# A change to a kernel

A Trainium2 kernel in raw Bass. Each change is traced through the code before it is run; then its result is given, and at the end why.

## The inputs

From the reference program:

~~~python
D_MODEL = 1024
BATCH = 1
SEQ = 1024
DEPTH = 2
N_MIXERS = 2
N_ATTN_LAYERS = (DEPTH + 1) // 2
N_MLSTM_LAYERS = DEPTH // 2
ATTN_HEADS = 16
ATTN_HEAD_DIM = D_MODEL // ATTN_HEADS
DILATION_PATTERNS = ((128, 1), (512, 4), (2048, 16))
N_GROUPS = len(DILATION_PATTERNS)
ATTN_GROUP_WIDTH = ATTN_HEADS * ATTN_HEAD_DIM
ATTN_IN_WIDTH = 3 * N_GROUPS * ATTN_GROUP_WIDTH
REL_BUCKETS = 32
REL_MAX_DISTANCE = 2048
MLSTM_HEADS = 4
MLSTM_V_DIM = D_MODEL // MLSTM_HEADS
MLSTM_QK_DIM = MLSTM_V_DIM // 2
MLSTM_CHUNK = 64
CONV_WIDTH = 4
MLSTM_QK_WIDTH = 2 * MLSTM_HEADS * MLSTM_QK_DIM
MLSTM_VW = MLSTM_HEADS * MLSTM_V_DIM
MLSTM_IN_WIDTH = MLSTM_QK_WIDTH + MLSTM_VW + D_MODEL + 2 * MLSTM_HEADS
D_FF = 4 * D_MODEL
EPS = 1e-6
kernel_name = "hybrid_dilated_attn_mlstm_trunk"
_drawn_inputs = setup_inputs
def setup_inputs(seed: int = 0) -> dict:
    key = jax.random.key(seed)
    ks = jax.random.split(key, 20)
    f32 = jnp.float32
    res_scale = (2.0 * DEPTH) ** -0.5
    nrm = lambda k, shape, sc: jax.random.normal(k, shape, f32) * sc
    f_bias = jnp.linspace(3.0, 6.0, MLSTM_HEADS, dtype=f32)
    gate_bias = jnp.concatenate([
        nrm(ks[9], (N_MLSTM_LAYERS, MLSTM_HEADS), 0.1),
        f_bias[None] + nrm(ks[10], (N_MLSTM_LAYERS, MLSTM_HEADS), 0.1)], axis=-1)
    return {
        "x": nrm(ks[0], (BATCH, SEQ, D_MODEL), 1.0),
        "mixer_norm": 1.0 + nrm(ks[1], (DEPTH, D_MODEL), 0.02),
        "mlp_norm": 1.0 + nrm(ks[2], (DEPTH, D_MODEL), 0.02),
        "rel_bias": nrm(ks[3], (REL_BUCKETS, N_GROUPS, ATTN_HEADS), 0.5),
        "attn_w_in": nrm(ks[4], (N_ATTN_LAYERS, D_MODEL, ATTN_IN_WIDTH), D_MODEL ** -0.5),
        "attn_q_gain": 1.0 + nrm(ks[5], (N_ATTN_LAYERS, N_GROUPS, ATTN_HEAD_DIM), 0.02),
        "attn_k_gain": 1.0 + nrm(ks[6], (N_ATTN_LAYERS, N_GROUPS, ATTN_HEAD_DIM), 0.02),
        "attn_w_out": nrm(ks[7], (N_ATTN_LAYERS, ATTN_GROUP_WIDTH, D_MODEL), ATTN_GROUP_WIDTH ** -0.5 * res_scale),
        "mlstm_w_in": nrm(ks[8], (N_MLSTM_LAYERS, D_MODEL, MLSTM_IN_WIDTH), D_MODEL ** -0.5),
        "mlstm_gate_bias": gate_bias,
        "mlstm_conv_w": nrm(ks[11], (N_MLSTM_LAYERS, CONV_WIDTH, MLSTM_QK_WIDTH), CONV_WIDTH ** -0.5),
        "mlstm_conv_b": nrm(ks[12], (N_MLSTM_LAYERS, MLSTM_QK_WIDTH), 0.02),
        "mlstm_out_gain": 1.0 + nrm(ks[13], (N_MLSTM_LAYERS, MLSTM_HEADS, MLSTM_V_DIM), 0.02),
        "mlstm_w_out": nrm(ks[14], (N_MLSTM_LAYERS, MLSTM_VW, D_MODEL), MLSTM_VW ** -0.5 * res_scale),
        "mlp_w_in": nrm(ks[15], (DEPTH, D_MODEL, D_FF), D_MODEL ** -0.5),
        "mlp_w_out": nrm(ks[16], (DEPTH, D_FF, D_MODEL), D_FF ** -0.5 * res_scale),
    }
def setup_inputs(seed=0):
    import zlib
    import numpy as np
    out = dict(_drawn_inputs(seed))
    spreads = {}
    factors = {'mixer_norm': 7.587,
     'mlp_norm': 3.364,
     'attn_q_gain': 8.0,
     'attn_k_gain': 8.0,
     'mlstm_conv_b': 200.0,
     'mlstm_out_gain': 186.36}
    for name, (base, spread) in spreads.items():
        noise = np.random.default_rng([zlib.crc32(name.encode()), seed]).standard_normal(out[name].shape)
        drawn = base * np.exp(spread * noise) if base else spread * noise
        out[name] = __import__('jax').numpy.asarray(drawn.astype(out[name].dtype))
    for name, factor in factors.items():
        out[name] = (out[name] * factor).astype(out[name].dtype)
    return out
~~~

## The kernel

This version passes the check below. Parts that the changes do not touch are left out, as marked.

~~~python
import math
from contextlib import ExitStack, contextmanager
import numpy as np
import concourse.bass as bass
from concourse import mybir
F32 = mybir.dt.float32
F32R = mybir.dt.float32r
ALU = mybir.AluOpType
ACT = mybir.ActivationFunctionType
AX = mybir.AxisListType
P = 128
DM = 1024
SEQ = 1024
KT = DM // P
TT = SEQ // P
HALF = 512
# ... lines 17 to 20 left out
HD = DM // HEADS
PAIRS = HEADS // 2
SECTIONS = PAIRS * NG
# ... lines 24 to 27 left out
MH = 4
DK = 128
DV = 256
CHUNKS = SEQ // P
# ... lines 32 to 48 left out
def split_matmul(pe, out, a_hi, a_lo, b_hi, b_lo, first, last):
    pe.matmul(out, a_hi, b_hi, start=first, stop=False)
    pe.matmul(out, a_hi, b_lo, start=False, stop=False)
    return pe.matmul(out, a_lo, b_hi, start=False, stop=last)
# ... lines 53 to 77 left out
def phase_semaphores(nc, prefix, earlier=()):
    made = list(earlier)
    def sem(name):
        made.append(nc.alloc_semaphore(name=prefix + name))
        return made[-1]
    yield sem
    nc.clear_and_free_semaphores(made)
    nc.all_engine_barrier()
# ... lines 86 to 92 left out
EARLY = KT // 2
# ... lines 94 to 96 left out
        sb = lambda n, s: ctx.enter_context(nc.sbuf_tensor(n, s, F32))
# ... lines 98 to 103 left out
        sb = lambda n, s, d=F32: ctx.enter_context(nc.sbuf_tensor(n, s, d, side="right"))
        self.w1 = sb("w1_hi", [P, KT, W3], F32R), sb("w1_lo", [P, KT, W3], F32R)
        self.raw = sb("raw", [P, 4, W3])
# ... lines 107 to 109 left out
        sb = lambda n, s, d: ctx.enter_context(nc.sbuf_tensor(n, s, d))
        self.w0 = sb("w0_hi", [P, KT, W3], F32R), sb("w0_lo", [P, KT, W3], F32R)
class FirstProjection:
    def __init__(self, nc, ctx, x_dram, xT, w_out, mlp_gain, mixer_gain):
        sb = lambda n, s, d=F32: ctx.enter_context(nc.sbuf_tensor(f"first_{n}", s, d))
        self.x_dram, self.xT, self.mlp_gain, self.mixer_gain = x_dram, xT, mlp_gain, mixer_gain
        self.sems = []
        self.stream = WeightStream(nc, ctx, self.sem_of(nc), "first", [w_out[n] for n in range(KT)])
        self.w7_hi, self.w7_lo = sb("w7_hi", [P, EARLY, P], F32R), sb("w7_lo", [P, EARLY, P], F32R)
        self.gain = sb("gain", [P, 2, KT])
        sb("gain_pad", [P, 112])
        self.w7_hi_done, self.w7_lo_done = self.sem_of(nc)("w7_hi_done"), self.sem_of(nc)("w7_lo_done")
    def sem_of(self, nc):
        def sem(name):
            self.sems.append(nc.alloc_semaphore(name="first_" + name))
            return self.sems[-1]
        return sem
    def load(self, sp, n):
        if 2 <= n < EARLY + 2:
            sp.wait_ge(self.w7_lo_done, n - 1)
        self.stream.load(sp, n)
    def high(self, act, n):
        raw = self.stream.raw[:, n % 2, (KT - 1) * P:KT * P]
        act.wait_ge(self.stream.raw_in[n % 2], 16 * (n // 2 + 1))
        act.copy(self.w7_hi[:, n, :], raw).then_inc(self.w7_hi_done, 1)
        act.copy(self.stream.hi[:, n % 2, :], self.stream.raw[:, n % 2, :]).then_inc(self.stream.hi_done, 1)
    def low(self, pool, n):
        raw = self.stream.raw[:, n % 2, (KT - 1) * P:KT * P]
        pool.wait_ge(self.w7_hi_done, n + 1)
        pool.tensor_tensor(self.w7_lo[:, n, :], raw, self.w7_hi[:, n, :].bitcast(F32), ALU.subtract).then_inc(self.w7_lo_done, 1)
        self.stream.low(pool, n)
def attention_phase(nc, ones, ident, buffers, first, banks, total, norm_gain, hT_hi, hT_lo, x_dram, x_rows, rel_bias, onehot, wqkv,
                    q_gain, k_gain, bias_dram, yT_dram):
    with ExitStack() as ctx:
        sb = lambda n, s, d=F32: ctx.enter_context(nc.sbuf_tensor(n, s, d))
        sem = ctx.enter_context(phase_semaphores(nc, "at_"))
        raw, sq, v_out = buffers.raw, buffers.sq, buffers.v_out
        w_hi, w_lo = (buffers.w0[0], buffers.w1[0]), (buffers.w0[1], buffers.w1[1])
# ... lines 148 to 184 left out
        part = sb("part", [64, NG, 2, 16])
        den = sb("den", [64, 2, 16])
        share = sb("share", [64, NG, 2, 16])
        ps_qk, ps_t, ps_s, ps_p, ps_o = banks[0:2], banks[3], banks[4:6], banks[6], banks[7]
        ps_bias = [ps_p, ps_o, ps_s[0]]
        stat_dram = nc.dram_tensor("stat_dram", [NG, 2, 2, SEQ], F32, kind="Internal").ap()
        v_dram = nc.dram_tensor("v_dram", [2, SEQ, P], F32, kind="Internal").ap()
# ... lines 192 to 198 left out
        squared, reduced, rs_done, qkn_done = sem("squared"), sem("reduced"), sem("rs_done"), sem("qkn_done")
# ... lines 200 to 217 left out
        y_in, y_hi_done, y_lo_done = [sem(f"y_in{k}") for k in range(KT - 1)], sem("y_hi_done"), sem("y_lo_done")
        piece_used, x_kept, gain_in = sem("piece_used"), sem("x_kept"), sem("gain_in")
        y_hi, y_lo = hT_hi, hT_lo
        block = ctx.enter_context(nc.Block())
# ... lines 222 to 383 left out
        def _(pe):
            def step(st, j):
                N = st
                T = TT * N + j
                U = T - TT
# ... lines 389 to 529 left out
        def _(act):
# ... lines 531 to 547 left out
            def step(st, j):
                N = st
                T = TT * N + j
                U = T - TT
# ... lines 552 to 655 left out
        def _(dve):
# ... lines 657 to 680 left out
            def step(st, j):
                N = st
                T = TT * N + j
                U = T - TT
# ... lines 685 to 845 left out
        def _(pool):
# ... lines 847 to 859 left out
            def step(st, j):
                N = st
                T = TT * N + j
                U = T - TT
# ... lines 864 to 882 left out
                if st == SECTIONS + 1 and j == 3:
                    first.low(pool, 2)
                if st == LAST_SUPER and j == 0:
                    first.low(pool, 3)
# ... lines 887 to 897 stand in the diff
        if n >= self.RAW:
            sp.wait_ge(self.lo_done, n - self.RAW + 1)
        sp.dma_start(self.raw[:, n % self.RAW, :], self.pieces[n]).then_inc(self.raw_in[n % self.RAW], 16)
    def high(self, act, n):
        if n >= len(self.pieces):
            return
        act.wait_ge(self.raw_in[n % self.RAW], 16 * (n // self.RAW + 1))
        if n >= self.begun + 2:
            done, value = self.done_at(n - 2)
            act.wait_ge(done, value)
        act.copy(self.hi[:, n % 2, :], self.raw[:, n % self.RAW, :]).then_inc(self.hi_done, 1)
    def low(self, pool, n):
        pool.wait_ge(self.hi_done, n + 1)
        pool.tensor_tensor(self.lo[:, n % 2, :], self.raw[:, n % self.RAW, :], self.hi[:, n % 2, :].bitcast(F32),
                           ALU.subtract).then_inc(self.lo_done, 1)
    def ready(self, pe, n):
        pe.wait_ge(self.lo_done, n + 1)
    def block(self, n, k):
        cols = slice(k * P, (k + 1) * P)
        return self.hi[:, n % 2, cols], self.lo[:, n % 2, cols]
    def row(self, n, kk):
        cols = slice(kk * HALF, (kk + 1) * HALF)
        return self.hi[:, n % 2, cols], self.lo[:, n % 2, cols]
CONV = 4
LINE_PAD = 24
PAD_COLS = SEQ + 56
QK_PIECES = 2 * MH
VO_CHUNKS = 4
VO_PIECES = 4 * VO_CHUNKS
# ... lines 927 to 932 stand in the diff
class CellPlan:
    def __init__(self, nc, ctx):
        sb = lambda n, s, d=F32: ctx.enter_context(nc.sbuf_tensor(f"plan_{n}", s, d))
        per_head = lambda n, d=F32: sb(n, [P, CHUNKS, MH], d)
        self.a, self.inter, self.floor = per_head("a"), per_head("inter"), per_head("floor")
        self.decay, self.key_w = per_head("decay"), per_head("key_w")
        self.row_hi, self.row_lo = per_head("row_hi", F32R), per_head("row_lo", F32R)
# ... lines 940 to 946 stand in the diff
        self.qk, self.v1, self.gates, self.plan, self.og_dram = qk, v1, gates, plan, og_dram
        self.gate_w, self.gate_bias, self.conv_w, self.conv_b = gate_w, gate_bias, conv_w, conv_b
        self.sig = sb("sig", [P, 2, HALF])
        self.a_turned, self.run_turned, self.top_turned = (sb(n, [CH, P]) for n in ("a_turned", "run_turned", "top_turned"))
        self.size, self.low, self.log_f = per_head("size"), per_head("low"), per_head("log_f")
# ... lines 952 to 955 left out
        self.upto, self.below = sb("upto", [P, P]), sb("below", [P, P])
# ... lines 957 to 961 left out
        self.cw = sb("cw", [P, QK_PIECES, CONV])
# ... lines 963 to 977 stand in the diff
            self.junk = sb("junk", [P, DV])
            self.r_den, self.sums = sb("r_den", [P, 2, MH]), sb("sums", [P, 2, MH])
            self.rms, self.factor, self.minus_half = sb("rms", [P, MH]), sb("factor", [P, MH]), sb("minus_half", [P, MH])
            sb("small_pad", [P, CELL_SMALL_PAD])
            self.W = sb("W", [P, 2, MH, P])
# ... lines 983 to 991 stand in the diff
        self.kw = rstd[:].rearrange("p (c h s) -> p c h s", c=2, h=MH)
# ... lines 993 to 999 stand in the diff
        self.kw_done, self.within, self.from_state, self.grown = sem("mc_kw_done"), sem("mc_within"), sem("mc_from_state"), sem("mc_grown")
# ... lines 1001 to 1009 stand in the diff
            sp.dma_start(self.og[:, c % 2, :], self.og_dram[c]).then_inc(self.og_in[c % 2], 16)
    def gpsimd(self, pool, products_done, products):
# ... lines 1012 to 1027 left out
        for c in range(CHUNKS + 1):
            if c + 3 < CHUNKS:
                if c >= 2:
                    pool.wait_ge(self.y_done, MH * (c - 1))
# ... lines 1032 to 1037 stand in the diff
                    pool.wait_ge(self.factored, c - 1)
                pool.tensor_tensor(self.rms[:], self.sums[:, (c - 1) % 2], self.minus_half[:], ALU.pow).then_inc(self.root, 1)
    def scalar(self, act):
# ... lines 1041 to 1047 left out
        def carry(c, h):
# ... lines 1049 to 1052 left out
            act.activation(self.carried[:, n % 2, :], self.ps_st[n % 2][:, 0:VW], ACT.Copy,
                           scale=self.plan.inter[:, c, h:h + 1]).then_inc(self.carried_done, 1)
        def square_sum(c, h):
# ... lines 1056 to 1060 left out
                act.wait_ge(self.summed, MH * c + h)
            act.activation(self.junk[:], self.num[:, c % 3, h, 0:DV], ACT.Square, scale=self.r_den[:, c % 2, h:h + 1],
# ... lines 1063 to 1070 stand in the diff
        key_weights(0, range(MH))
        key_weights(1, range(MH))
        for c in range(CHUNKS):
# ... lines 1074 to 1086 left out
            if c + 2 < CHUNKS:
                key_weights(c + 2, range(2, MH))
            if c >= 1:
# ... lines 1090 to 1095 stand in the diff
            keep_y(c, 0)
            keep_y(c, 1)
    def vector(self, dve):
# ... lines 1099 to 1111 left out
        def head(c, h):
            n = MH * c + h
            dve.wait_ge(self.carried_done, n + 1)
            dve.wait_ge(self.within, n + 1)
            if c >= 3:
                dve.wait_ge(self.y_done, n - 3 * MH + 1)
            dve.tensor_tensor(self.num[:, c % 3, h, :], self.ps_in[n % 2][:, 0:VW], self.carried[:, n % 2, :], ALU.add)\
                .then_inc(self.num_done, 1)
            dve.wait_ge(self.grown, n + 1)
            if c >= 1:
                dve.wait_ge(self.state_done, n - MH + 1)
            dve.scalar_tensor_tensor(self.state[:, h, :], self.state[:, h, :], self.plan.decay[:, c, h:h + 1], self.ps_d[:, 0:VW],
                                     ALU.mult, ALU.add).then_inc(self.state_done, 1)
# ... lines 1125 to 1138 left out
        def factors(c):
# ... lines 1140 to 1142 left out
            dve.tensor_tensor(self.factor[:], self.r_den[:, c % 2], self.rms[:], ALU.mult).then_inc(self.factored, 1)
        def outputs(c, heads):
            dve.wait_ge(self.factored, c + 1)
            dve.wait_ge(self.og_in[c % 2], 16 * (c // 2 + 1))
            for h in heads:
                if c >= 1:
# ... lines 1149 to 1154 stand in the diff
            weigh_keys(c)
        for c in range(CHUNKS):
            head(c, 0)
            if c >= 2:
                factors(c - 2)
                outputs(c - 2, (0, 1))
            head(c, 1)
# ... lines 1162 to 1167 stand in the diff
                weigh_scores(c + 2)
            if c >= 1:
# ... lines 1170 to 1180 stand in the diff
            if c >= 2:
                pe.wait_ge(self.W_done, c)
# ... lines 1183 to 1185 left out
            pe.matmul(self.ps_row[c][:], self.plan.ones[:], flat(self.spread_lo[:, c % 2]), start=False, stop=True).then_inc(self.rows_mm, 1)
        def scores(c):
            cols = slice(c * P, (c + 1) * P)
# ... lines 1189 to 1192 left out
            for h in range(MH):
                mm = pe.matmul(self.ps_s[:, h * P:(h + 1) * P], self.qk[:, MH + h, cols], self.qk[:, h, cols], start=True, stop=True)
            mm.then_inc(self.scored, 1)
        def keys(c):
# ... lines 1197 to 1204 stand in the diff
        def head(c, h):
            n = MH * c + h
            if n >= 2:
                pe.wait_ge(self.carried_done, n - 1)
            if c >= 1:
                pe.wait_ge(self.state_done, n - MH + 1)
            pe.matmul(self.ps_st[n % 2][:, 0:VW], self.qk[:, h, c * P:(c + 1) * P], self.state[:, h, :], start=True, stop=True)\
                .then_inc(self.from_state, 1)
            pe.wait_ge(self.W_done, c + 1)
            if n >= 2:
                pe.wait_ge(self.num_done, n - 1)
            else:
                pe.wait_ge(self.E_done, MH * (n + 1))
            pe.matmul(self.ps_in[n % 2][:, 0:VW], self.W[:, c % 2, h, :], self.v1[:, c, h, :], start=True, stop=True).then_inc(self.within, 1)
            pe.wait_ge(self.kw_done, c + 1)
            if n >= 1:
                pe.wait_ge(self.state_done, n)
# ... lines 1222 to 1234 stand in the diff
        bank_read(1)
# ... lines 1236 to 1238 left out
        bank_read(3)
# ... lines 1240 to 1279 stand in the diff
            for q in range(2 * KT):
# ... lines 1281 to 1302 left out
        for key in order:
            user_before[key] = users.get(bank_of[key])
# ... lines 1305 to 1311 stand in the diff
            return read_place[key] + 1
        def piece_done(n):
# ... lines 1314 to 1321 left out
            if v % 4 == 3:
                return tile_mm, TT * (v // 4 + 1)
            return product, len(order) + 3 * (v // 4) + v % 4 + 1
        pieces = [w_out[n] for n in range(KT)]
# ... lines 1326 to 1350 stand in the diff
        if mixes:
            cell.begin(sem, banks, total, rstd)
        block = ctx.enter_context(nc.Block())
# ... lines 1354 to 1361 left out
        def wait_h(pe, stage, k, half):
            m = 2 * k + half
            pe.wait_ge(h_lo_done, 2 * KT * stage + (m if stage else outs.index(m)) + 1)
        @block.sync
        def _(sp):
            def store_gates(c):
# ... lines 1368 to 1381 stand in the diff
                    sp.dma_start(mix.cb[:], mix.conv_b).then_inc(small_in, 16)
                    sp.dma_start(mix.g_raw[:], mix.gate_w).then_inc(small_in, 16)
# ... lines 1384 to 1389 stand in the diff
                store_gates(VO_CHUNKS - 1)
                for i in range(OG_SLOTS):
                    sp.wait_ge(og_out[i], 16 * len(range(i, TT * VO_CHUNKS // 2, OG_SLOTS)))
                cell.sync(sp)
            if out_dram is not None:
                for m in range(2 * KT):
                    d, half = final_output(1, m)
                    sp.wait_ge(freed, read(final_key(1, m)))
                    sp.dma_start(out_dram[d][:, half_cols(half)], xT[:, d, half_cols(half)]).then_inc(stored, 16)
# ... lines 1399 to 1405 stand in the diff
                stream.low(pool, MIX0 + 1)
                pool.wait_ge(freed, read(("mlp", FCH - 1, 2 * KT - 1, 1)))
                pool.memset(mix.padded[:, :, 0:CONV - 1], 0.0).then_inc(zeroed, 1)
                pool.memset(mix.v1[:, :, :, DV:VW], 1.0).then_inc(zeroed, 1)
                pool.memset(mix.upto[:], 1.0).then_inc(const_set, 1)
                pool.memset(mix.below[:], 0.0).then_inc(const_set, 1)
# ... lines 1412 to 1425 left out
        def _(act):
            def final_tile(stage, m):
                d, half = final_output(stage, m)
                cols = half_cols(half)
                count = 2 * KT * stage + m
                act.wait_ge(freed, read(final_key(stage, m)))
                act.activation(hT_hi[:, d, cols], xT[:, d, cols], ACT.Copy, scale=gain[:, stage, d:d + 1]).then_inc(h_hi_done, 1)
                if count >= 2:
                    act.wait_ge(x_summed, count - 1)
                act.activation(squares[:, m % 2], xT[:, d, cols], ACT.Square).then_inc(x_squared, 1)
# ... lines 1436 to 1442 left out
            if begun:
                stream.high(act, EARLY)
                stream.high(act, EARLY + 1)
                for m, i in enumerate(outs):
                    if i > PROJECTED and i % 2 == 1:
# ... lines 1448 to 1467 stand in the diff
                        if half == 1 and n > MLP0:
                            stream.high(act, n + 2)
                        if q < KT:
                            m = 2 * KT * c + 2 * q + half
                            act.wait_ge(freed, read(("mlp", c, q, half)))
                            act.activation(hid_hi[:, q, half_cols(half)], positive[:, half, :], ACT.Square).then_inc(hid_hi_done, 1)
# ... lines 1474 to 1520 left out
        def _(dve):
# ... lines 1522 to 1543 left out
            def sum_tile(stage, m):
                d, half = final_output(stage, m)
                cols = half_cols(half)
# ... lines 1547 to 1549 left out
                dve.scalar_tensor_tensor(hT_lo[:, d, cols], xT[:, d, cols], gain[:, stage, d:d + 1],
                                         hT_hi[:, d, cols].bitcast(F32), ALU.mult, ALU.subtract).then_inc(h_lo_done, 1)
                dve.wait_ge(x_squared, count + 1)
                if d == 0:
                    dve.tensor_copy(total[:, cols], squares[:, m % 2]).then_inc(x_summed, 1)
                else:
# ... lines 1556 to 1566 stand in the diff
                if m >= 1:
                    sum_tile(0, m - 1)
            sum_tile(0, 2 * KT - 1)
            for c in range(FCH):
                for q in range(2 * KT):
                    if c == 0 and q == 0:
                        factors(0)
                    for half in range(2):
                        key = ("mlp", c, q, half)
                        cols = half_cols(half)
# ... lines 1577 to 1699 left out
            for m in range(TT * VO_CHUNKS // 2):
                c, t = divmod(m, TT)
                dve.wait_ge(tile_mm, m + 1)
# ... lines 1703 to 1708 stand in the diff
        def _(pe):
            def means(stage):
                pe.wait_ge(x_summed, 2 * KT * (stage + 1))
                for half in range(2):
                    key = ("mean", stage, half)
                    wait_bank(pe, key)
                    pe.matmul(bank(key)[:], ones[:], total[:, half_cols(half)], start=True, stop=True).then_inc(product, 1)
                if stage == 1:
                    key = ("mean", 1, 2)
                    wait_bank(pe, key)
                    for t in range(TT):
# ... lines 1720 to 1725 stand in the diff
                if begun and i < PROJECTED:
# ... lines 1727 to 1738 stand in the diff
            for c in range(FCH):
# ... lines 1740 to 1841 left out
def trunk(nc, xT_in, x_rows, mixer_gain, mlp_gain, rel_bias, onehot, wqkv, q_gain, k_gain, attn_wo, qk_pieces, vo_pieces,
# ... lines 1843 to 1845 left out
    og_dram = nc.dram_tensor("og_dram", [TT, P, DM], F32, kind="Internal").ap()
    with ExitStack() as ctx:
        ones = ctx.enter_context(nc.sbuf_tensor("ones", [P, P], F32))
        ident = ctx.enter_context(nc.sbuf_tensor("ident", [P, P], F32))
        ctx.enter_context(nc.sbuf_tensor("line_pad", [P, LINE_PAD], F32, side="right"))
        total = ctx.enter_context(nc.sbuf_tensor("total", [P, SEQ], F32, side="right"))
# ... lines 1852 to 1854 left out
        xT = ctx.enter_context(nc.sbuf_tensor("xT", [P, KT, SEQ], F32, side="right"))
        with ExitStack() as cell:
            gates = cell.enter_context(nc.sbuf_tensor("mlstm_gates", [P, TT, 2 * MH], F32))
            with ExitStack() as early:
# ... lines 1859 to 1870 stand in the diff
                banks = [dense.enter_context(nc.psum_tensor(n, [P, HALF], F32))
                         for n in ("ps_qk0", "ps_qk1", "ps_free", "ps_t", "ps_s0", "ps_s1", "ps_p", "ps_o")]
                attention_phase(nc, ones, ident, buffers, first, banks, total, mixer_gain[0], hid[0], hid[1], xT_in, x_rows, rel_bias, onehot,
                                wqkv, q_gain, k_gain, bias_dram, yT_dram)
# ... lines 1875 to 1890 stand in the diff
           mlstm_gate_bias, mlstm_conv_w, mlstm_conv_b, mlstm_out_gain, mlstm_w_out, mlp_w_in, mlp_w_out):
# ... lines 1892 to 1894 left out
    lay = np.ascontiguousarray
    w_in = mlstm_w_in[0]
    per_tile = lambda v: lay(v.reshape(-1, KT, P).transpose(0, 2, 1))
    arrays = {
# ... lines 1899 to 1901 left out
        "mlp_gain": per_tile(mlp_norm),
# ... lines 1903 to 1908 left out
        "qk_pieces": stationary_pieces(w_in[:, :DM]),
        "vo_pieces": lay(w_in[:, DM:3 * DM].reshape(4, 2, P, VO_CHUNKS, HALF).transpose(3, 0, 2, 1, 4)).reshape(VO_PIECES, P, DM),
        "gate_w": lay(w_in[:, 3 * DM:].reshape(KT, P, 2 * MH).transpose(1, 0, 2)),
# ... lines 1912 to 1918 stand in the diff
    }
# ... lines 1920 to 1926 left out
~~~

## The check

Each version is built for the chip and then run in the instruction-level simulator with its race detector on. The run must end, and the outputs must be finite and agree with the reference within bounds. A version can fail by a data race, a semaphore race, a deadlock, NaN or inf, wrong values, a read of memory that it has not written, or a refusal by the build. The simulator fills memory that was never written with NaN and refuses most reads of bytes that still belong to an earlier tile.

## Change 1, to the kernel above

~~~diff
--- before.py
+++ after.py
@@ -887,11 +887,11 @@
             run_supersteps(step)
 class WeightStream:
     RAW = 2
-    def __init__(self, nc, ctx, sem, name, pieces, done_at=None, begun=0):
-        self.pieces, self.done_at, self.begun = pieces, done_at, begun
-        self.raw = ctx.enter_context(nc.sbuf_tensor(f"{name}_raw", [P, self.RAW, DM], F32))
-        self.hi = ctx.enter_context(nc.sbuf_tensor(f"{name}_w_hi", [P, 2, DM], F32R))
-        self.lo = ctx.enter_context(nc.sbuf_tensor(f"{name}_w_lo", [P, 2, DM], F32R))
+    def __init__(self, nc, ctx, sem, name, pieces, side="left"):
+        self.pieces, self.done_at, self.begun = pieces, None, 0
+        self.raw = ctx.enter_context(nc.sbuf_tensor(f"{name}_raw", [P, self.RAW, DM], F32, side=side))
+        self.hi = ctx.enter_context(nc.sbuf_tensor(f"{name}_w_hi", [P, 2, DM], F32R, side=side))
+        self.lo = ctx.enter_context(nc.sbuf_tensor(f"{name}_w_lo", [P, 2, DM], F32R, side=side))
         self.raw_in = [sem(f"raw_in{i}") for i in range(self.RAW)]
         self.hi_done, self.lo_done = sem("w_hi_done"), sem("w_lo_done")
     def load(self, sp, n):
@@ -927,6 +927,7 @@
 VW = DV + 1
 OG_SLOTS = 6
 CELL_HOLD = 4480
+SECOND_GAP = 1920
 CELL_SMALL_PAD = 192
 def half_cols(half):
     return slice(half * HALF, (half + 1) * HALF)
@@ -940,7 +941,7 @@
         self.mask = sb("mask", [P, MH, P], F32R)
         self.ones, self.ident = sb("ones", [P, P], F32R), sb("ident", [P, P], F32R)
 class Mixer:
-    def __init__(self, nc, ctx, qk, v1, gates, plan, og_dram, gate_w, gate_bias, conv_w, conv_b):
+    def __init__(self, nc, ctx, qk, v1, gates, plan, og_dram, gate_w, gate_bias, conv_w, conv_b, out_gain):
         sb = lambda n, s, d=F32: ctx.enter_context(nc.sbuf_tensor(f"mi_{n}", s, d))
         per_head = lambda n: sb(n, [P, CHUNKS, MH])
         CH = CHUNKS * MH
@@ -963,15 +964,50 @@
         self.cb = sb("cb", [P, QK_PIECES])
         self.rcol = sb("rcol", [P, TT])
         self.gT = self.sig[0:2 * MH].rearrange("p a c -> p (a c)")
+        self.out_gain = out_gain
         self.og_slot = [self.sig[:, i, :] for i in range(2)]
         self.og_slot += [self.padded[:, i // 2, (i % 2) * HALF:(i % 2 + 1) * HALF] for i in range(4)]
         sb("pad", [P, 80])
+class SecondProjection:
+    SKIPPED = (0, 2)
+    def __init__(self, nc, w_out, mlp_gain):
+        self.mlp_gain = mlp_gain
+        self.sems = []
+        with ExitStack() as below:
+            right = lambda n, s, d=F32: below.enter_context(nc.sbuf_tensor(f"second_{n}", s, d, side="right"))
+            self.rstd = right("rstd", [P, SEQ])
+            self.hid_lo = right("hid_lo", [P, KT, SEQ], F32R)
+            right("hold", [P, 2 * SEQ])
+            self.stream = WeightStream(nc, below, self.sem_of(nc), "second", [w_out[n] for n in range(KT)], "right")
+        with ExitStack() as below:
+            left = lambda n, s, d=F32: below.enter_context(nc.sbuf_tensor(f"second_{n}", s, d))
+            self.hid_hi = left("hid_hi", [P, KT, SEQ], F32R)
+            self.hT_hi, self.hT_lo = left("hT_hi", [P, KT, SEQ], F32R), left("hT_lo", [P, KT, SEQ], F32R)
+            self.positive, self.squared = left("positive", [P, 2, HALF]), left("squared", [P, HALF])
+            self.squares = left("squares", [P, 2, HALF])
+            left("gap", [P, SECOND_GAP])
+            self.gain = left("gain", [P, 2, KT])
+        self.hid = self.hid_hi, self.hid_lo, self.positive, self.squared, self.squares
+        self.product, self.gain_in = self.sem_of(nc)("product"), self.sem_of(nc)("gain_in")
+    def sem_of(self, nc):
+        def sem(name):
+            self.sems.append(nc.alloc_semaphore(name="second_" + name))
+            return self.sems[-1]
+        return sem
+    def load_gain(self, sp):
+        sp.dma_start(self.gain[:, 0, :], self.mlp_gain).then_inc(self.gain_in, 16)
+    def project(self, pe, out, n, ks):
+        for k in ks:
+            w_hi, w_lo = self.stream.block(n, k)
+            mm = split_matmul(pe, out[:], w_hi, w_lo, self.hid_hi[:, k, 0:HALF], self.hid_lo[:, k, 0:HALF], k == 0, k == KT - 1)
+        return mm
 class MlstmCell:
-    def __init__(self, nc, ident, plan, qk, v1, og_dram):
-        self.ident, self.plan, self.qk, self.v1, self.og_dram = ident, plan, qk, v1, og_dram
+    def __init__(self, nc, ident, plan, qk, v1, og_dram, second):
+        self.ident, self.plan, self.qk, self.v1, self.og_dram, self.second = ident, plan, qk, v1, og_dram, second
         with ExitStack() as below:
             sb = lambda n, s, d=F32: below.enter_context(nc.sbuf_tensor(f"mc_{n}", s, d))
-            sb("hold", [P, CELL_HOLD])
+            sb("hold", [P, CELL_HOLD - 2 * DM])
+            self.og = sb("og", [P, 2, DM])
             self.spread_hi, self.spread_lo = sb("spread_hi", [P, 2, MH, P], F32R), sb("spread_lo", [P, 2, MH, P], F32R)
             self.num = sb("num", [P, 3, MH, VW])
             self.carried = sb("carried", [P, 2, VW])
@@ -983,9 +1019,7 @@
             self.y = sb("y", [P, DM])
         with ExitStack() as below:
             sb = lambda n, s: below.enter_context(nc.sbuf_tensor(f"mc_{n}", s, F32, side="right"))
-            sb("right_hold", [P, SEQ])
-            self.yT = sb("yT", [P, KT, SEQ])
-            self.og = sb("og", [P, 2, DM])
+            sb("right_hold", [P, (KT + 1) * SEQ])
             self.state = sb("state", [P, MH, VW])
     def begin(self, sem, banks, total, rstd):
         self.E = total[:].rearrange("p (c h s) -> p c h s", c=2, h=MH)
@@ -993,7 +1027,6 @@
         self.ps_in, self.ps_s, self.ps_k, self.ps_w = [banks[0], banks[3]], banks[1], banks[2], banks[4]
         self.ps_st, self.ps_d = [banks[5], banks[6]], banks[7]
         self.ps_row = [self.ps_in[0], self.ps_in[1]] + [self.ps_s] * (CHUNKS - 2)
-        self.ps_y = [self.ps_w, self.ps_k]
         self.og_in = [sem(f"mc_og_in{i}") for i in range(2)]
         self.built, self.spread_done, self.rows_mm = sem("mc_built"), sem("mc_spread_done"), sem("mc_rows_mm")
         self.E_done, self.scored, self.k_turned, self.W_done = sem("mc_E_done"), sem("mc_scored"), sem("mc_k_turned"), sem("mc_W_done")
@@ -1001,9 +1034,18 @@
         self.carried_done, self.num_done, self.state_done = sem("mc_carried_done"), sem("mc_num_done"), sem("mc_state_done")
         self.den_step, self.meaned, self.factored = sem("mc_den_step"), sem("mc_meaned"), sem("mc_factored")
         self.table, self.summed, self.root = sem("mc_table"), sem("mc_summed"), sem("mc_root")
-        self.y_done, self.y_turned, self.y_kept = sem("mc_y_done"), sem("mc_y_turned"), sem("mc_y_kept")
+        self.y_done, self.y_turned, self.y_kept, self.y_split = sem("mc_y_done"), sem("mc_y_turned"), sem("mc_y_kept"), sem("mc_y_split")
+    def ps_y(self, c, part):
+        return self.ps_k if part and c >= CHUNKS - 2 else self.ps_w
     def sync(self, sp):
         for c in range(CHUNKS):
+            if c == 2:
+                self.second.stream.load(sp, 0)
+                self.second.stream.load(sp, 1)
+                self.second.load_gain(sp)
+            if c == 5:
+                self.second.stream.load(sp, 2)
+                self.second.stream.load(sp, 3)
             if c >= 2:
                 sp.wait_ge(self.og_in[c % 2], 16 * (c // 2))
                 sp.wait_ge(self.y_done, MH * (c - 1))
@@ -1032,6 +1074,8 @@
                 else:
                     pool.wait_ge(self.num_done, MH * c + 2)
                 spread(c + 3)
+            if c < 2:
+                self.second.stream.low(pool, c)
             if c >= 1:
                 pool.wait_ge(self.meaned, c)
                 if c >= 2:
@@ -1063,8 +1107,8 @@
                            accum_out=self.sums[:, c % 2, h:h + 1]).then_inc(self.summed, 1)
         def keep_y(c, part):
             act.wait_ge(self.y_turned, 2 * c + part + 1)
-            act.copy(self.yT[:, 4 * part:4 * part + 4, c * P:(c + 1) * P],
-                     self.ps_y[part][:].rearrange("p (k t) -> p k t", k=4)).then_inc(self.y_kept, 1)
+            act.copy(self.second.hid_hi[:, 4 * part:4 * part + 4, c * P:(c + 1) * P],
+                     self.ps_y(c, part)[:].rearrange("p (k t) -> p k t", k=4)).then_inc(self.y_kept, 1)
         act.activation(self.junk[:, 0:1], self.plan.inter[:, 0, 0:1], ACT.Exp).then_inc(self.table, 1)
         act.wait_ge(self.table, 1)
         act.wait_ge(self.built, 3)
@@ -1090,6 +1134,8 @@
                 square_sum(c - 1, 3)
             if c >= 2:
                 keep_y(c - 2, 1)
+            else:
+                self.second.stream.high(act, c)
         for h in range(MH):
             square_sum(CHUNKS - 1, h)
         for c in range(CHUNKS - 2, CHUNKS):
@@ -1149,6 +1195,11 @@
                     dve.wait_ge(self.y_turned, 2 * c - 1 + h // 2)
                 dve.scalar_tensor_tensor(self.y[:, h * DV:(h + 1) * DV], self.num[:, c % 3, h, 0:DV], self.factor[:, h:h + 1],
                                          self.og[:, c % 2, h * DV:(h + 1) * DV], ALU.mult, ALU.mult).then_inc(self.y_done, 1)
+        def split_y(c, part):
+            dve.wait_ge(self.y_kept, 2 * c + part + 1)
+            rows, cols = slice(4 * part, 4 * part + 4), slice(c * P, (c + 1) * P)
+            dve.tensor_tensor(self.second.hid_lo[:, rows, cols], self.ps_y(c, part)[:].rearrange("p (k t) -> p k t", k=4),
+                              self.second.hid_hi[:, rows, cols].bitcast(F32), ALU.subtract).then_inc(self.y_split, 1)
         dve.wait_ge(self.built, 3)
         for c in range(2):
             weigh_scores(c)
@@ -1162,6 +1213,8 @@
             if c >= 2:
                 outputs(c - 2, (2, 3))
             head(c, 2)
+            if c >= 2:
+                split_y(c - 2, 0)
             head(c, 3)
             denominators(c)
             if c + 2 < CHUNKS:
@@ -1170,11 +1223,16 @@
                 mean_squares(c - 1)
             if c + 2 < CHUNKS:
                 weigh_keys(c + 2)
+            if c >= 2:
+                split_y(c - 2, 1)
         factors(CHUNKS - 2)
         outputs(CHUNKS - 2, range(MH))
         mean_squares(CHUNKS - 1)
         factors(CHUNKS - 1)
         outputs(CHUNKS - 1, range(MH))
+        for c in range(CHUNKS - 2, CHUNKS):
+            split_y(c, 0)
+            split_y(c, 1)
     def tensor(self, pe, bank_read):
         def rows(c):
             pe.wait_ge(self.spread_done, c + 1)
@@ -1197,8 +1255,6 @@
             cols = slice(c * P, (c + 1) * P)
             if c >= 1:
                 pe.wait_ge(self.kw_done, c)
-            if c >= 4:
-                pe.wait_ge(self.y_kept, 2 * (c - 4) + 2)
             for h in range(MH):
                 mm = pe.transpose(self.ps_k[:, h * P:(h + 1) * P], self.qk[:, MH + h, cols], self.ident[:])
             mm.then_inc(self.k_turned, 1)
@@ -1222,13 +1278,15 @@
             pe.matmul(self.ps_d[:, 0:VW], self.kw[:, c % 2, h, :], self.v1[:, c, h, :], start=True, stop=True).then_inc(self.grown, 1)
         def turn_y(c, part):
             pe.wait_ge(self.y_done, MH * c + 2 * part + 2)
-            if part == 1:
-                pe.wait_ge(self.kw_done, min(c + 4, CHUNKS))
-            if c:
-                pe.wait_ge(self.y_kept, 2 * (c - 1) + part + 1)
+            if part and c == CHUNKS - 2:
+                pe.wait_ge(self.kw_done, CHUNKS)
+            elif part and c == CHUNKS - 1:
+                pe.wait_ge(self.y_split, 2 * c)
+            elif c or part:
+                pe.wait_ge(self.y_split, 2 * c + part - (c == CHUNKS - 1))
             for j in range(4):
                 f = 4 * part + j
-                mm = pe.transpose(self.ps_y[part][:, j * P:(j + 1) * P], self.y[:, f * P:(f + 1) * P], self.ident[:])
+                mm = pe.transpose(self.ps_y(c, part)[:, j * P:(j + 1) * P], self.y[:, f * P:(f + 1) * P], self.ident[:])
             mm.then_inc(self.y_turned, 1)
         bank_read(0)
         rows(0)
@@ -1240,40 +1298,51 @@
         rows(1)
         pe.wait_ge(self.built, 3)
         bank_read(7)
-        for c in range(CHUNKS + 2):
+        for c in range(CHUNKS):
             if c + 1 < CHUNKS:
                 scores(c + 1)
                 keys(c + 1)
-            if c < CHUNKS:
-                head(c, 0)
+            head(c, 0)
             if c + 2 < CHUNKS:
                 rows(c + 2)
-            if c < CHUNKS:
-                head(c, 1)
+            head(c, 1)
             if c >= 2:
                 turn_y(c - 2, 0)
-            if c < CHUNKS:
-                head(c, 2)
-                head(c, 3)
+            head(c, 2)
+            head(c, 3)
             if c >= 2:
                 turn_y(c - 2, 1)
+        second = self.second
+        pe.wait_ge(self.y_split, CHUNKS)
+        second.stream.ready(pe, 0)
+        pe.wait_ge(self.W_done, CHUNKS)
+        second.project(pe, self.ps_s, 0, range(KT)).then_inc(second.product, 1)
+        turn_y(CHUNKS - 2, 0)
+        turn_y(CHUNKS - 2, 1)
+        second.stream.ready(pe, 1)
+        pe.wait_ge(self.num_done, MH * CHUNKS)
+        second.project(pe, self.ps_in[0], 1, range(KT // 2))
+        turn_y(CHUNKS - 1, 0)
+        turn_y(CHUNKS - 1, 1)
+        second.project(pe, self.ps_in[0], 1, range(KT // 2, KT)).then_inc(second.product, 1)
 def hidden_buffers(nc, ctx, name):
     sb = lambda n, s, d=F32: ctx.enter_context(nc.sbuf_tensor(f"{name}_{n}", s, d))
     return (sb("hid_hi", [P, KT, SEQ], F32R), sb("hid_lo", [P, KT, SEQ], F32R), sb("positive", [P, 2, HALF]),
             sb("squared", [P, HALF]), sb("squares", [P, 2, HALF]))
-def dense_block(nc, name, xT, total, rstd, ones, ident, hT_hi, hT_lo, hid, w_out, yT, first, banks, y_gain,
+def dense_block(nc, name, xT, total, rstd, ones, ident, hT_hi, hT_lo, hid, w_out, first, second, banks,
                 w1, w2, mlp_gain, vo_qk_pieces, mix, cell, out_dram):
     with ExitStack() as ctx:
         sb = lambda n, s, d=F32: ctx.enter_context(nc.sbuf_tensor(f"{name}_{n}", s, d))
         begun = first is not None
-        sem = ctx.enter_context(phase_semaphores(nc, f"{name}_", first.sems if begun else ()))
+        lead = first if begun else second
+        sem = ctx.enter_context(phase_semaphores(nc, f"{name}_", lead.sems))
         mixes = mix is not None
         plan = mix.plan if mixes else None
         CH = CHUNKS * MH
         flat = lambda t: t[:].rearrange("p c h -> p (c h)")
         MLP0 = KT
         MIX0 = KT + 2 * KT * FCH
-        outs = (0, 1, 2, 3, 8, 4, 9, 5, 10, 6, 11, 7, 12, 13, 14, 15) if begun else tuple(range(2 * KT))
+        outs = (0, 1, 2, 3, 8, 4, 9, 5, 10, 6, 11, 7, 12, 13, 14, 15) if begun else (0, 2, 1, 3) + tuple(range(4, 2 * KT))
         order = [("out", i // 2, i % 2) for i in outs]
         reads = list(order)
         for c in range(FCH):
@@ -1305,7 +1374,8 @@
             users[bank_of[key]] = key
         read_place = {key: i for i, key in enumerate(reads)}
         last_key = order[-1]
-        product, freed, tile_mm = sem("product"), sem("freed"), sem("tile_mm")
+        product = sem("product") if begun else second.product
+        freed, tile_mm = sem("freed"), sem("tile_mm")
         def produced(key):
             return place[key] + 1
         def read(key):
@@ -1326,25 +1396,20 @@
         pieces += [w1[c, q] if q < KT else w2[c, q - KT] for c in range(FCH) for q in range(2 * KT)]
         pieces += vo_qk_pieces
         hid_hi, hid_lo, positive, squared, squares = hid
+        stream, gain, ps = lead.stream, lead.gain, banks
+        stream.pieces, stream.done_at = pieces, piece_done
         if begun:
-            stream, gain, ps = first.stream, first.gain, banks
-            stream.pieces, stream.done_at, stream.begun = pieces, piece_done, EARLY
-        else:
-            stream = WeightStream(nc, ctx, sem, name, pieces, piece_done)
-            gain = sb("gain", [P, 2, KT])
-            y_gain_sb = sb("y_gain", [P, KT])
-            ps = [ctx.enter_context(nc.psum_tensor(f"{name}_ps{i}", [P, HALF], F32)) for i in range(8)]
+            stream.begun = EARLY
+        gain_in = sem("gain_in") if begun else second.gain_in
         def bank(key):
             return ps[bank_of[key]]
-        gain_in = sem("gain_in")
-        y_hi_done, y_lo_done = sem("y_hi_done"), sem("y_lo_done")
         x_squared, x_summed, h_hi_done, h_lo_done = sem("x_squared"), sem("x_summed"), sem("h_hi_done"), sem("h_lo_done")
         root_done, rstd_done = sem("root_done"), sem("rstd_done")
         hid_squared, hid_hi_done, hid_lo_done = sem("hid_squared"), sem("hid_hi_done"), sem("hid_lo_done")
         stored = sem("stored")
         small_in, zeroed, g_hi_done, g_lo_done = sem("small_in"), sem("zeroed"), sem("g_hi_done"), sem("g_lo_done")
         conved, silu_done, q_scaled = sem("conved"), sem("silu_done"), sem("q_scaled")
-        v_done, sig_done = sem("v_done"), sem("sig_done")
+        v_done, sig_done, out_gain_in, gained = sem("v_done"), sem("sig_done"), sem("out_gain_in"), sem("gained")
         const_set, gate_size, gate_lut, log_f_done = sem("const_set"), sem("gate_size"), sem("gate_lut"), sem("log_f_done")
         a_done, run_done, chain, plan_ready, plan_exps = sem("a_done"), sem("run_done"), sem("chain"), sem("plan_ready"), sem("plan_exps")
         og_out = [sem(f"og_out{i}") for i in range(OG_SLOTS)] if mixes else None
@@ -1368,14 +1433,9 @@
                 for t in range(TT):
                     m = TT * (c - VO_CHUNKS // 2) + t
                     slot = m % OG_SLOTS
-                    sp.wait_ge(sig_done, m + 1)
+                    sp.wait_ge(gained, m + 1)
                     sp.dma_start(mix.og_dram[t, :, half_cols(c - VO_CHUNKS // 2)], mix.og_slot[slot]).then_inc(og_out[slot], 16)
-            if not begun:
-                stream.load(sp, 0)
-                sp.dma_start(gain[:, 0, :], mlp_gain).then_inc(gain_in, 16)
-                sp.dma_start(y_gain_sb[:], y_gain).then_inc(gain_in, 16)
-                stream.load(sp, 1)
-            for n in range(EARLY + 2 if begun else 2, len(pieces)):
+            for n in range(EARLY + 2 if begun else 4, len(pieces)):
                 if mixes and n == MIX0 - 2:
                     sp.wait_ge(product, produced(("mlp", FCH - 1, KT - 1, 1)))
                     sp.dma_start(mix.cw[:], mix.conv_w).then_inc(small_in, 16)
@@ -1384,6 +1444,9 @@
                     sp.dma_start(mix.gb[:], mix.gate_bias.to_broadcast([P, 2 * MH])).then_inc(small_in, 16)
                 stream.load(sp, n)
                 v = n - MIX0 - QK_PIECES
+                if v == 2:
+                    sp.wait_ge(silu_done, 1)
+                    sp.dma_start(cell.y[:], mix.out_gain.to_broadcast([P, DM])).then_inc(out_gain_in, 16)
                 if v % 4 == 1 and VO_CHUNKS // 2 < v // 4 < VO_CHUNKS:
                     store_gates(v // 4 - 1)
             if mixes:
@@ -1399,7 +1462,7 @@
                 sp.wait_ge(stored, 16 * 2 * KT)
         @block.gpsimd
         def _(pool):
-            for n in range(EARLY if begun else 0, MIX0):
+            for n in range(EARLY if begun else 2, MIX0):
                 stream.low(pool, n)
             if mixes:
                 stream.low(pool, MIX0)
@@ -1448,20 +1511,15 @@
                         stream.high(act, i // 2 + 2)
                     final_tile(0, m)
             else:
-                stream.high(act, 0)
-                act.wait_ge(gain_in, 32)
-                for k in range(KT):
-                    act.activation(hid_hi[:, k, :], yT[:, k, :], ACT.Copy, scale=y_gain_sb[:, k:k + 1]).then_inc(y_hi_done, 1)
-                for n in range(KT):
-                    stream.high(act, n + 1)
-                    for half in range(2):
-                        final_tile(0, 2 * n + half)
+                act.wait_ge(gain_in, 16)
+                for m, i in enumerate(outs):
+                    if i % 2 == 1:
+                        stream.high(act, i // 2 + 2)
+                    final_tile(0, m)
             for c in range(FCH):
                 for q in range(2 * KT):
                     n = MLP0 + 2 * KT * c + q
                     if c == 0 and q == 0:
-                        if not begun:
-                            stream.high(act, n + 1)
                         roots(0)
                         stream.high(act, n + 2)
                     for half in range(2):
@@ -1556,11 +1614,7 @@
                     dve.wait_ge(x_summed, count if again else count - 1)
                     dve.tensor_tensor(total[:, cols], total[:, cols], squares[:, m % 2], ALU.add).then_inc(x_summed, 1)
             if not begun:
-                dve.wait_ge(gain_in, 32)
-                for k in range(KT):
-                    dve.wait_ge(y_hi_done, k + 1)
-                    dve.scalar_tensor_tensor(hid_lo[:, k, :], yT[:, k, :], y_gain_sb[:, k:k + 1], hid_hi[:, k, :].bitcast(F32),
-                                             ALU.mult, ALU.subtract).then_inc(y_lo_done, 1)
+                dve.wait_ge(gain_in, 16)
             for m in range(2 * KT):
                 d, half = final_output(0, m)
                 add_to_x(("out", d, half), d, half, None)
@@ -1703,6 +1757,11 @@
                 dve.tensor_scalar(mix.v1[:, t, 2 * c:2 * c + 2, 0:DV], ps[t][:].rearrange("p (h d) -> p h d", d=DV),
                                   mix.rcol[:, t:t + 1], None, ALU.mult).then_inc(v_done, 1)
             dve.wait_ge(v_done, TT * VO_CHUNKS // 2)
+            dve.wait_ge(out_gain_in, 16)
+            for m in range(TT * VO_CHUNKS // 2):
+                slot = mix.og_slot[m % OG_SLOTS]
+                dve.wait_ge(sig_done, m + 1)
+                dve.tensor_tensor(slot, slot, cell.y[:, half_cols(m // TT)], ALU.mult).then_inc(gained, 1)
             dve.wait_ge(plan_exps, 4)
             cell.vector(dve)
         @block.tensor
@@ -1720,6 +1779,8 @@
                         mm = pe.matmul(bank(key)[:, t:t + 1], total[:, t * P:(t + 1) * P], ones[:, 0:1], start=True, stop=True)
                     mm.then_inc(product, 1)
             for i in outs:
+                if not begun and i in second.SKIPPED:
+                    continue
                 n, half = divmod(i, 2)
                 key = ("out", n, half)
                 cols = half_cols(half)
@@ -1727,12 +1788,10 @@
                     mm = split_matmul(pe, bank(key)[:], first.w7_hi[:, n, :], first.w7_lo[:, n, :],
                                       hid_hi[:, KT - 1, cols], hid_lo[:, KT - 1, cols], False, True)
                 else:
-                    if half == 0:
+                    if half == 0 or not begun:
                         stream.ready(pe, n)
                     wait_bank(pe, key)
                     for k in range(KT):
-                        if not begun and i == 0:
-                            pe.wait_ge(y_lo_done, k + 1)
                         w_hi, w_lo = stream.block(n, k)
                         mm = split_matmul(pe, bank(key)[:], w_hi, w_lo, hid_hi[:, k, cols], hid_lo[:, k, cols], k == 0, k == KT - 1)
                 mm.then_inc(product, 1)
@@ -1859,12 +1918,13 @@
                 hid = hidden_buffers(nc, early, "first")
             with ExitStack() as below:
                 buffers.below_first(nc, below)
+            second = SecondProjection(nc, mlstm_wo, mlp_gain[1])
             qk = cell.enter_context(nc.sbuf_tensor("mlstm_qk", [P, QK_PIECES, SEQ], F32))
             v1 = cell.enter_context(nc.sbuf_tensor("mlstm_v1", [P, TT, MH, VW], F32))
             plan = CellPlan(nc, cell)
             with ExitStack() as dense:
-                mlstm = MlstmCell(nc, ident, plan, qk, v1, og_dram)
-                mix = Mixer(nc, dense, qk, v1, gates, plan, og_dram, gate_w, gate_bias, conv_w, conv_b)
+                mlstm = MlstmCell(nc, ident, plan, qk, v1, og_dram, second)
+                mix = Mixer(nc, dense, qk, v1, gates, plan, og_dram, gate_w, gate_bias, conv_w, conv_b, out_gain)
                 with ExitStack() as below:
                     buffers.below_stream(nc, below)
                 first = FirstProjection(nc, dense, xT_in, xT, attn_wo, mlp_gain[0], mixer_gain[1])
@@ -1875,16 +1935,12 @@
                 rstd = dense.enter_context(nc.sbuf_tensor("first_rstd", [P, SEQ], F32, side="right"))
                 hT_lo = dense.enter_context(nc.sbuf_tensor("first_hT_lo", [P, KT, SEQ], F32R, side="right"))
                 hT_hi = dense.enter_context(nc.sbuf_tensor("first_hT_hi", [P, KT, SEQ], F32R, side="right"))
-                dense_block(nc, "first", xT, total, rstd, ones, ident, hT_hi, hT_lo, hid, attn_wo, None, first, banks, None,
+                dense_block(nc, "first", xT, total, rstd, ones, ident, hT_hi, hT_lo, hid, attn_wo, first, None, banks,
                             w1[0], w2[0], mlp_gain[0],
                             [qk_pieces[n] for n in range(QK_PIECES)] + [vo_pieces[n] for n in range(VO_PIECES)], mix, mlstm, None)
-        hT_lo = ctx.enter_context(nc.sbuf_tensor("second_hT_lo", [P, KT, SEQ], F32R, side="right"))
-        hT_hi = ctx.enter_context(nc.sbuf_tensor("second_hT_hi", [P, KT, SEQ], F32R, side="right"))
-        rstd = ctx.enter_context(nc.sbuf_tensor("second_rstd", [P, SEQ], F32, side="right"))
-        ctx.enter_context(nc.sbuf_tensor("second_lead", [P, 64], F32))
-        hid = hidden_buffers(nc, ctx, "second")
-        dense_block(nc, "second", xT, total, rstd, ones, ident, hT_hi, hT_lo, hid, mlstm_wo, mlstm.yT, None, None, out_gain,
-                    w1[1], w2[1], mlp_gain[1], [], None, None, out)
+                banks = [mlstm.ps_s, mlstm.ps_st[0], mlstm.ps_in[0], mlstm.ps_st[1], mlstm.ps_in[1], mlstm.ps_k, mlstm.ps_w, mlstm.ps_d]
+                dense_block(nc, "second", xT, total, second.rstd, ones, ident, second.hT_hi, second.hT_lo, second.hid, mlstm_wo, None, second,
+                            banks, w1[1], w2[1], mlp_gain[1], [], None, None, out)
 def stationary_pieces(w):
     return np.ascontiguousarray(w.reshape(KT, P, KT, P).transpose(2, 1, 0, 3)).reshape(KT, P, DM)
 def kernel(x, mixer_norm, mlp_norm, rel_bias, attn_w_in, attn_q_gain, attn_k_gain, attn_w_out, mlstm_w_in,
@@ -1912,7 +1968,7 @@
         "gate_bias": lay(mlstm_gate_bias),
         "conv_w": lay(mlstm_conv_w[0].reshape(CONV, KT, P).transpose(2, 1, 0)),
         "conv_b": lay(mlstm_conv_b[0].reshape(KT, P).T),
-        "out_gain": lay(mlstm_out_gain[0].reshape(KT, P).T),
+        "out_gain": lay(mlstm_out_gain.reshape(1, DM)),
         "mlstm_wo": stationary_pieces(mlstm_w_out[0]),
         "w1": lay(mlp_w_in.reshape(depth, KT, P, FCH, KT, P).transpose(0, 3, 4, 2, 1, 5)).reshape(depth, FCH, KT, P, DM),
         "w2": lay(mlp_w_out.reshape(depth, FCH, KT, P, KT, P).transpose(0, 1, 4, 3, 2, 5)).reshape(depth, FCH, KT, P, DM),
~~~

### Trace

1. The hunks in order.
- `WeightStream.__init__` gains `side`; `done_at` and `begun` are set later.
- `SECOND_GAP = 1920` is new. `Mixer` takes `out_gain`.
- `SecondProjection` lays out right and left buffers of the second block at cell time, and owns the semaphores `product`, `gain_in` and those of its stream.
- `MlstmCell`: `og` moves from right to left inside the hold; `yT` becomes `second.hid_hi`; `y_split` is new; `ps_y(c, part)` is `ps_w`, or `ps_k` for part 1 of c = 6, 7.
- Cell queues: SP loads pieces 0 to 3 and the gain; Pool makes lows 0, 1; Act makes highs 0, 1; DVE runs `split_y`; PE projects ("out",0,0) into `ps_s` and ("out",1,0) into `ps_in[0]`.
- `dense_block`: `outs` is (0,2,1,3,4..15) for the second; stream and gain come from `lead`; `gained` multiplies the gate by `out_gain` held in `cell.y`.
- `trunk` and host: banks permuted, `out_gain` is [1, DM].

2. Does the stream still find its arguments? `stream.pieces, stream.done_at = pieces, piece_done` runs while the block is built. During the cell, `high(act, n)` runs with n = 0, 1, and `begun` = 0: `if n >= self.begun + 2` is false, so `done_at` None is never called. For `first`, `high` is its own method in attention. `first.stream.begun = EARLY` is kept by `if begun`. The `WeightStream` call in `FirstProjection` passes five arguments, which fits.

3. Stream loads in the cell. Load 0 and 1 go to raw slots 0, 1 with no wait (RAW = 2). Load 2 waits `lo_done` ≥ 1, load 3 waits ≥ 2. Pool makes lows 0, 1 at c = 0, 1. Act makes highs at c = 0, 1. SP issues loads 0, 1 at c = 2 of its loop. Can SP reach c = 2 early? For c = 0, 1 it has only og loads, so loads 0 and 1 go out before the wait `y_done` ≥ 4. No cycle: Act c = 0 waits for raw_in[0] = 16, which needs nothing of the cell. At c = 5, loads 2 and 3 wait on lows 0, 1, long done. Raw-slot semaphore: load 2 increments `raw_in[0]` to 32 after `high(0)` waited 16; low 0 follows high 0, so the wait of 16 was met before the increment. Ordered.

4. Second block: SP starts at n = 4: load 4 waits `lo_done` ≥ 3, given by Pool `range(2, MIX0)`. High 2 at the first odd i. `outs` = 0, 2, 1, 3, 4, 5, ...: i = 1 gives `stream.high(0 + 2)`, i = 3 gives high 3, i = 5 gives high 4, ... i = 15 gives high 9. Then roots and `high(n + 2)` with n = 8 gives 10. Next highs 11 on. All of 2..10 appear once, in order. High 2 overwrites hi slot 0, waiting on `done_at(0)`, the done of piece 0, which is ("out",0,1), the third product. Is it required that high 2 be issued before final_tile of i = 1? High 2 waits for product ≥ 3, PE produces i = 1 without it. Act before has final_tile of i = 0, 2, which DVE adds from products 1, 2. No cycle.

5. Does the third product need a bank held? Lines of bank assignment are left out; the order of `outs` and the reads appear to follow `bank_of`. New banks: `[ps_s, ps_st[0], ps_in[0], ps_st[1], ps_in[1], ps_k, ps_w, ps_d]`. ("out",0,0) must have bank 0 and ("out",1,0) bank 2 in the block's list, as the cell wrote `ps_s` and `ps_in[0]`. If banks are numbered by 2n + half, key 2 gives bank 2: list index 2 is `ps_in[0]`. The list matches index i, and it is a deliberate fit; the numbering lines are hidden.

6. Product counting: `place[key] + 1` with order (0,2,1,3). Cell increments second.product twice, in the order 0 then 2. PE skips i in (0, 2) in the block, then i = 1 increments to 3. Matches. `done_at` for out pieces is in the hidden `piece_done`; piece n needs the later of its halves. Piece 0: max place (0,2) is 3. Piece 1: place of i = 3 is 4. For PE reading piece 1 in the block, `stream.ready(pe, n)` is now called for each half, harmless.

7. Are semaphores allocated before being cleared? `second.sems` pass through `phase_semaphores(nc, "second_", lead.sems)`, cleared at the second block's end. But names: `sem("...")` in the second block uses prefix `second_`; `second_product` is not made anew (`sem("product") if begun`), `second_gain_in` likewise. `first_gain_in` was not in `FirstProjection.sems`, so `sem("gain_in")` under begun is new. Do the first block's clears touch the second's semaphores? `made` holds only first's. Good. The number of semaphores: 10 more live during attention and first. Second: raw_in 2, hi, lo, product, gain_in = 6. The total cannot be formed from the print.

8. Buffers. Right side of `SecondProjection` from the point under xT: rstd 1024 floats, hid_lo 8192, hold 2048, raw 2048, hi 2048, lo 2048. Cell right: hold 9·1024 = 9216, then `state` 4·257 = 1028. So `state` lies at 9216 to 10244, and `second_hold` covers 9216 to 11264. `state` fits in the hold; hid_lo ends at 9216. The stream raw begins at 11264 to 13312, hi to 15360, lo to 17408. What of the first block's right buffers lives there? first_rstd 0 to 1024, first_hT_lo 1024 to 9216, first_hT_hi 9216 to 17408 (if rstd is the first after xT). The cell uses `rstd` as `kw`, 0 to 1024; second.rstd is the same range, and is written only in the block. hid_lo covers first_hT_lo exactly; stream covers the upper 6144 of hT_hi. First hT is read by the last VO products in PE.

9. Is stream load 0 of the second ordered after those reads? SP arrives at `cell.sync` after `store_gates(VO_CHUNKS - 1)`, which waits `gained` ≥ 16, and gained waits `sig_done` and, before, `dve.wait_ge(v_done, 16)`. All 32 tiles of V and gate have been read by then, so the matmuls are complete. Then `og_out` waits. hT is free. hid_lo is written by DVE after the same. hid_hi is on the left.

10. Left side. `SecondProjection` left starts after `gates` (64 floats): 64. hid_hi 8192 → 8256; hT_hi → 16448; hT_lo → 24640; positive 1024 → 25664; squared 512 → 26176; squares 1024 → 27200; gap 1920 → 29120; gain 16 → 29136. Cell: qk starts at 64: 8192 → 8256. So hid_hi overlays `mlstm_qk` exactly. Is hid_hi written while qk is read? `self.qk` has QK_PIECES = 8 rows [P, 8, SEQ]: row h query, row MH + h key. `keep_y(c, part)` writes `hid_hi[:, 4*part:4*part+4, c*P:(c+1)*P]`, part 0 rows 0-3 columns of chunk c, i.e. the queries of chunk c; part 1 the keys of chunk c. Both are used only at chunk c: scores(c), keys(c), head(c, h). At keep_y(c) y_turned is after y_done of c, which follows all heads of c. So the bytes are dead. This is a deliberate overlay.

11. Does a wait order it for the race detector? keep_y waits `y_turned` from PE, whose transposes follow heads(c) on PE in order; matmuls complete in order. Act's own qk writes come earlier, and PE waits for their `silu_done` before the cell. DVE reads of qk: weights of keys use ps_k. Fine.

12. v1 starts at 8256: 8·4·257 = 8224 → 16480, overlapping hT_hi, and 32 floats of hT_lo (16448 to 16480). hT is written in the second block only, after the barrier. Plan: a, inter, floor, decay, key_w, row_hi, row_lo each 32 = 224, then mask 512, ones and ident 256. → 16480 + 224 + 512 + 256 = 17472, if nothing is hidden. Cell below: hold 4480 − 2048 = 2432 → 19904; og 2048 → 21952; spread 2·1024 = 2048 → 24000; num 3·4·257 = 3084 → 27084; carried 514 → 27598; junk 256, r_den 8, sums 8, rms 4, factor 4, minus_half 4, pad 192 → 28074; W 1024 → 29098; then further lines, E or `y` 1024 → 30122 at least. The gain 29120 to 29136 would fall in `y` if `y` follows W directly at 29098.

13. Is gain then overwritten? `second.load_gain(sp)` writes gain at c = 2 while `y` may be written. Rows are padded: small tiles of 8 or 4 floats may take 32-byte units, the sum shifting by a few. Lines 982 and 983 of the before version show the end as `self.W`, then `self.y`. The diff context at 983 shows `self.y = sb("y", [P, DM])` directly after `self.W` (line 982). So y follows W: the layout is W then y with no gap, unless alignment moves it. Gain [P, 2, KT] at 29120..29136, y at 29098.. 30122.

14. Correcting step 12 for alignment and for the `low` names: rms 4, factor 4, minus_half 4 floats = 16 B each. With 32-byte units: rms 8, factor 8, minus_half 8 adds 12: W starts 28086. carried 514 → 520 adds 6: 28092. num 3084 → 3088 adds 4: 28096. W ends 29120. So gain at 29120 equals the start of `y`: y is 29120 to 30144. The round number 29120 matches exactly, so the gap was sized to land gain at y's start, or at a hidden neighbour. A deliberate placement on y would be a fault: the load at c = 2 would be overwritten by DVE's y writes.

15. Is anything in the class hidden between? Lines 933 to 939 are printed (`row_lo` in the last), and 940 is `self.mask`. The hunk at 963 prints up to `self.carried` (line 977), then lines 978 to 982 are printed, and 983 is `self.y`. All printed: junk, r_den, sums, rms, factor, minus_half, small_pad, W, y. Plan lines: sb list printed 934-941 complete. `v1` 8224·4 = 32896 B, multiple of 32. `gates` 64. So with exact sums gain lies on y's first 16 columns.16. Testing against other alignments: with no rounding gain lands at y columns 22 to 37; with 64-byte rounding W ends near 29168 and gain falls in W. In each case it lies in a buffer the cell writes. The base before `qk` and `hid_hi` is the same, since `second` is built just before `qk` and closes its own stack.

17. Is there an order? SP issues `dma_start(self.gain[:, 0, :], ...)` at c = 2, before the waits of that trip; its only signal is `gain_in`, waited for in the second block. DVE `outputs(0, (0, 1))` writes `self.y[:, 0:256]` after `factored` ≥ 1 and `og_in[0]` ≥ 16, neither of which follows the gain load. `turn_y` reads the same bytes. Nothing orders DMA and DVE. Later trips to c = 7 also overwrite columns 0 to 7, so the second block would scale by y values.

18. Remaining places. `split_y` gives DVE one PSUM input and one SBUF input, legal. Act's copy finishes through `y_kept` before the DVE read of that bank. PE in `turn_y(c, 1)` waits `y_split` 2c + 1 for c up to 5, so `ps_w` is free; c = 6 part 0 waits 12, c = 6 part 1 uses `ps_k` and waits `kw_done` ≥ CHUNKS, c = 7 part 0 waits 14 − 1 = 13, c = 7 part 1 waits 14: consistent with split order. The projection of columns 0 to 511 needs chunks 0 to 3, 8 splits: `y_split` ≥ CHUNKS.

19. Forecast: the order on the rings, the turns and the product counts hold. The gain's 64 bytes per partition lie on `mc_y`, with an unordered DMA write against DVE writes and PE reads. The race comes before any wrong value is compared. The hidden bank numbering stays open, but does not alter this.

Verdict before the run: it fails with a data race (chance of passing: 12 in 100).

### Result

The version failed with a data race.

~~~text
RaceCondition: Single-core race (core 0)
WRITE(mc_y) without proper synchronization with prior op WRITE(second_gain) that updates second_gain_in to 16, but this WRITE only waited on second_gain_in >= 0. The prior op is SDMA packets on HWDGE queue of SP (qSPDynamicHW) engines 0,1,2,3,4,5,6,7,8,9,10,11,12,13,14,15 (#785 on engine 0).
Prior Instruction I-22424 :  SP DMACopy out=[dt.float32@second_gain_set:[[16, 128], [1, 8]]] in=[dt.float32@in_mlp_gain_set+1024:[[8, 128], [1, 8]]] queue=qSPDynamicHW mode=Copy oob_is_err=True cce_op=AluOpType.bypass single_packet=False ant_dge_precooked=True  update:S[second_gain_in]+=16
Current Instruction I-24969 : DVE TensorScalarPtr wait:S[first_mc_og_in0]>=16 out=[dt.float32@mc_y_set:[[1024, 128], [1, 256]]] in=[dt.float32@mc_num_set:[[3084, 128], [1, 256]], dt.float32@mc_factor_set:[[4, 128], [1, 1]], dt.float32@mc_og_set:[[2048, 128], [1, 256]]] op0=AluOpType.mult reverse0=False op1=AluOpType.mult reverse1=False apply_transpose=False is_tensor_scalar_addr=False is_scalar_tensor_tensor=True is_tensor_tensor_scan=False negate_second_output=False  update:S[first_mc_y_done]++1
~~~

## Trying a fix

Steps 14 to 17 found it: the `second_gain` DMA, I-22424, raising `second_gain_in` to 16, has no order before DVE's I-24969 writing `mc_y`. The gain needs bytes no cell buffer writes; the right `hold` beyond `state` is spare, whatever padding the left has.

~~~diff
--- before.py
+++ after.py
@@ -928,5 +928,4 @@
 OG_SLOTS = 6
 CELL_HOLD = 4480
-SECOND_GAP = 1920
 CELL_SMALL_PAD = 192
 def half_cols(half):
@@ -978,5 +977,7 @@
             self.rstd = right("rstd", [P, SEQ])
             self.hid_lo = right("hid_lo", [P, KT, SEQ], F32R)
-            right("hold", [P, 2 * SEQ])
+            right("hold", [P, SEQ + HALF])
+            self.gain = right("gain", [P, 2, KT])
+            right("hold_end", [P, HALF - 2 * KT])
             self.stream = WeightStream(nc, below, self.sem_of(nc), "second", [w_out[n] for n in range(KT)], "right")
         with ExitStack() as below:
@@ -986,6 +987,4 @@
             self.positive, self.squared = left("positive", [P, 2, HALF]), left("squared", [P, HALF])
             self.squares = left("squares", [P, 2, HALF])
-            left("gap", [P, SECOND_GAP])
-            self.gain = left("gain", [P, 2, KT])
         self.hid = self.hid_hi, self.hid_lo, self.positive, self.squared, self.squares
         self.product, self.gain_in = self.sem_of(nc)("product"), self.sem_of(nc)("gain_in")
~~~

`state` takes 1028 floats of the 2048 behind `hid_lo`; the gain takes 1536 to 1552, and the stream keeps its place. The bytes likely lay in `first_hT_hi`, whose reads end before SP enters the cell, as stream load 0 already needs. The right side grows by nothing and the left shrinks. Left to fear are the bank order and bounds in left-out lines, or another overlay that this race hid. Chance of passing: 77 in 100.

The patched version passed the check.

The run confirms the new place of the gain; it was not run on a chip. The patch cures the fault with no added wait and keeps the early load, giving up only the left placement and its gap. The part of the right side between `hid_lo` and the stream still sums to 2048 floats: 1536, 16 and 496. That these bytes lay in `first_hT_hi` rests on left-out lines, and the run does not show it. The printed code shows no other place to mend.

## Why change 1 failed

`SecondProjection` reserves its buffers from closed stacks, so the allocator does not keep them apart from the cell's buffers. Only the address sums and the waits do. The rule that decides the case comes from the race detector's message: a write to bytes that a prior DMA writes must be ordered after that DMA's completion.

Before the change the gain was allocated and loaded inside the second `dense_block`, after the block that holds the cell. A chip is harmed too: by the code, the outputs of later chunks write `y` over the gain (not run).

The trace in hindsight. The forecast was right. Steps 12 to 17 decided it: the address sums, then the missing wait between the gain load and the writes of `y`.

Step 7 is false where it says "10 more live during attention": its own list gives 6, namely two `raw_in`, `w_hi_done`, `w_lo_done`, `product` and `gain_in`.

Step 5 rested on the left-out bank numbering, and step 8 assumed that `first_rstd` is the first buffer after `xT`. The patched version keeps the same banks, turn order and other overlays, and its pass is consistent with both in the simulator. The exact column of the overlap stays open, since the rounding is not printed.

To carry over. When a buffer is reserved from a closed stack so that it overlays a later phase's memory, add up both layouts in bytes. For each byte written early, check that the running phase's earlier accesses to it are ordered before that write, and that the phase does not write it again before the later phase has used it.
